# A change to a kernel

A Trainium2 kernel in Tile. Each change is traced through the code before it is run; then its result is given, and at the end why.

## The inputs

From the reference program:

~~~python
D_MODEL = 1024
BATCH = 1
SEQ = 256
DEPTH = 2
GRID_W = 64
CTX_LEN = 256
EPS = 1e-6
NEG_INF = -1e30
POOL_GROUPS = 4
POOL_GROUP_DIM = 128
POOL_DIM = POOL_GROUPS * POOL_GROUP_DIM
POOL_WINDOWS = (2, 4, 8, 16)
HEAD_DIM = 64
N_HEADS = 8
N_KV_HEADS = 2
GQA_GROUP = N_HEADS // N_KV_HEADS
Q_DIM = N_HEADS * HEAD_DIM
KV_DIM = N_KV_HEADS * HEAD_DIM
AB_IN_DIM = POOL_DIM + Q_DIM + 2 * KV_DIM
AB_OUT_DIM = POOL_DIM + Q_DIM
WINDOW = 128
BLOCK = 128
ROPE_THETA = 10000.0
GDN_HEADS = 8
GDN_HEAD_DIM = 128
GDN_DIM = GDN_HEADS * GDN_HEAD_DIM
CONV_K = 5
CHUNK = 64
GDN_IN_DIM = 4 * GDN_DIM + 4 * GDN_HEADS
D_FF = 2816
N_EXPERTS = 8
TOP_K = 2
D_EXPERT = 3584
kernel_name = 'hybrid_pool_swa_gdn_moe_dit'
_drawn_inputs = setup_inputs
def setup_inputs(seed: int = 0) -> dict:
    key = jax.random.key(seed)
    ks = jax.random.split(key, 40)
    f32 = jnp.float32
    D = D_MODEL
    def nrm(i, shape, scale):
        return jax.random.normal(ks[i], shape, f32) * scale
    def gain(i, n):
        return 1.0 + 0.05 * jax.random.normal(ks[i], (n,), f32)
    dt = jnp.exp(jax.random.uniform(ks[27], (2, GDN_HEADS), f32, minval=math.log(1e-3), maxval=math.log(1e-1)))
    dt_bias = dt + jnp.log(-jnp.expm1(-dt))
    return {
        'x': nrm(0, (BATCH, SEQ, D), 1.0),
        'c': nrm(1, (BATCH, D), 1.0),
        'ctx': nrm(2, (BATCH, CTX_LEN, D), 1.0),
        'c_ctx': nrm(3, (D,), 1.0),
        'l0_mod_w': nrm(4, (D, 6 * D), 0.5 * D ** -0.5),
        'l0_mod_b': nrm(5, (6 * D,), 0.02),
        'l0_mix_pre': gain(6, D),
        'l0_mix_post': gain(7, D),
        'l0_ffn_pre': gain(8, D),
        'l0_ffn_post': gain(9, D),
        'l0_w_in': nrm(10, (D, AB_IN_DIM), D ** -0.5),
        'l0_pool_w': nrm(11, (POOL_GROUPS, POOL_GROUP_DIM, POOL_GROUP_DIM), POOL_GROUP_DIM ** -0.5),
        'l0_pool_scale': gain(12, POOL_DIM),
        'l0_sinks': nrm(13, (N_HEADS,), 0.5),
        'l0_w_out': nrm(14, (AB_OUT_DIM, D), AB_OUT_DIM ** -0.5),
        'l0_ffn_w1': nrm(15, (D, D_FF), D ** -0.5),
        'l0_ffn_w3': nrm(16, (D, D_FF), D ** -0.5),
        'l0_ffn_w2': nrm(17, (D_FF, D), D_FF ** -0.5),
        'l1_mod_w': nrm(18, (D, 6 * D), 0.5 * D ** -0.5),
        'l1_mod_b': nrm(19, (6 * D,), 0.02),
        'l1_mix_pre': gain(20, D),
        'l1_mix_post': gain(21, D),
        'l1_ffn_pre': gain(22, D),
        'l1_ffn_post': gain(23, D),
        'l1_w_in': nrm(24, (D, GDN_IN_DIM), D ** -0.5),
        'l1_conv_w': nrm(25, (CONV_K, 3 * GDN_DIM), CONV_K ** -0.5),
        'l1_a_log': jnp.log(jax.random.uniform(ks[26], (2, GDN_HEADS), f32, minval=1.0, maxval=16.0)),
        'l1_dt_bias': dt_bias,
        'l1_out_norm': gain(28, GDN_HEAD_DIM),
        'l1_w_out': nrm(29, (GDN_DIM, D), GDN_DIM ** -0.5),
        'l1_router': nrm(30, (D, N_EXPERTS), D ** -0.5),
        'l1_moe_w1': nrm(31, (N_EXPERTS, D, D_EXPERT), D ** -0.5),
        'l1_moe_w3': nrm(32, (N_EXPERTS, D, D_EXPERT), D ** -0.5),
        'l1_moe_w2': nrm(33, (N_EXPERTS, D_EXPERT, D), D_EXPERT ** -0.5),
    }
def setup_inputs(seed=0):
    import zlib
    import numpy as np
    out = dict(_drawn_inputs(seed))
    spreads = {}
    factors = {'l0_sinks': 8.0, 'l1_mix_post': 2.87, 'l1_ffn_post': 4.36, 'l1_out_norm': 2.668}
    for name, (base, spread) in spreads.items():
        noise = np.random.default_rng([zlib.crc32(name.encode()), seed]).standard_normal(out[name].shape)
        drawn = base * np.exp(spread * noise) if base else spread * noise
        out[name] = jnp.asarray(drawn.astype(out[name].dtype))
    for name, factor in factors.items():
        out[name] = (out[name] * factor).astype(out[name].dtype)
    return out
~~~

## The kernel

This version passes the check below. Parts that the changes do not touch are left out, as marked.

~~~python
import math
from contextlib import ExitStack
import numpy as np
import concourse.bass as bass
import concourse.tile as tile
from concourse import mybir
from concourse._compat import with_exitstack
F32 = mybir.dt.float32
F32R = mybir.dt.float32r
I32 = mybir.dt.int32
AF = mybir.ActivationFunctionType
OP = mybir.AluOpType
AX = mybir.AxisListType
P = 128
D = 1024
KD = D // P
SEQ = 256
CTX = 256
T = SEQ + CTX
EPS = 1e-6
FFB = 22
NE = 8
FE = 3584
NCH = FE // 512
HD = 128
NH = 8
# ... lines 27 to 32 stand in the diff
    parts = {}
    parts["ident"] = np.eye(P)
    sel = np.zeros((P, 2, P))
    for r in range(2):
        sel[p % 32 == r, r, :] = 1.0
    parts["sel"] = sel.reshape(P, -1)
    parts["tri"] = (p[:, None] <= p[None, :]).astype(float)
    parts["trir"] = (p[:, None] >= p[None, :]).astype(float)
    parts["tris"] = (p[:, None] < p[None, :]).astype(float)
    parts["iota"] = np.broadcast_to(p[None, :], (P, P)).astype(float)
    parts["m16"] = ((p[:, None] % 32) // 16 == np.arange(32)[None, :] // 16).astype(float)
    parts["expand"] = np.repeat((p[:, None] // 16 == np.arange(8)[None, :]).astype(float), 16, 1)
    parts["m64"] = ((p[:, None] // 64 == p[None, :] // 64) & (p[:, None] // 16 != p[None, :] // 16)).astype(float)
    parts["id16"] = (p[:, None] % 16 == np.arange(16)[None, :]).astype(float)
    parts["ew"] = np.broadcast_to(np.arange(NE, 0, -1.0)[None, :], (P, NE))
    cols, at = [], 0
    for name, a in parts.items():
# ... lines 50 to 52 left out
        cols.append(a)
    return np.concatenate(cols, 1)
def _mixer_constants():
    half = 32
    inv = np.float32(10000.0) ** (-np.arange(0, half, 2, dtype=np.float32) / np.float32(half))
# ... lines 58 to 61 left out
    for p in range(P):
        d = p % 64
        f = d % 16
        ang = pos[d // 32] * inv[f]
# ... lines 66 to 72 left out
    for g, w in enumerate((2, 4, 8, 16)):
# ... lines 74 to 81 left out
def _layout(i):
# ... lines 83 to 85 left out
    o["ctx"] = a["ctx"][0]
    o["cT"] = np.stack([a["c"][0].reshape(KD, P).T, a["c_ctx"].reshape(KD, P).T], -1)
    for l in ("l0", "l1"):
        o[l + "_mod"] = a[l + "_mod_w"].reshape(2, 4, P, 12, 512).transpose(3, 0, 2, 1, 4).reshape(12, 2, P, 2048)
        o[l + "_modb"] = a[l + "_mod_b"].reshape(12, 512)
        o[l + "_pre"] = np.stack([a[l + "_mix_pre"].reshape(KD, P).T, a[l + "_ffn_pre"].reshape(KD, P).T], 1)
# ... lines 92 to 97 left out
    o["pool_s"] = a["l0_pool_scale"].reshape(4, P).T
# ... lines 99 to 105 left out
    blocks, taps = [], []
    for h0 in range(0, NH, 2):
        for c in (1, 2, 0, 3):
            for h in (h0, h0 + 1):
                at = c * NH * HD + h * HD
                blocks.append(w[:, at:at + HD].reshape(KD, P, HD).transpose(1, 0, 2))
                if c < 3:
                    taps.append(a["l1_conv_w"][:, at:at + HD].T)
    o["w_qkvz"] = np.stack(blocks, 0).reshape(4, 4, 2, P, 1024).transpose(0, 1, 3, 2, 4).reshape(4, 4, P, 2048)
# ... lines 115 to 118 left out
    o["out_norm"] = a["l1_out_norm"].reshape(HD, 1)
# ... lines 120 to 123 left out
    o["moe2"] = a["l1_moe_w2"].reshape(NE, NCH, 2, 2, P, D).transpose(0, 1, 2, 4, 3, 5).reshape(NE, NCH, 2, P, 2048)
    o["w_out1"] = a["l1_w_out"].reshape(4, 2, P, D).transpose(0, 2, 1, 3).reshape(4, P, 2048)
    return {k: np.ascontiguousarray(v) for k, v in o.items()}
class Ctx:
    pass
@with_exitstack
def trunk(ctx, tc, I, out, dbg=None, stop=None):
    nc = tc.nc
    dbg = dbg or {}
    V, S, G, TE = nc.vector, nc.scalar, nc.gpsimd, nc.tensor
    PSUM = bass.MemoryType.PSUM
    cp = ctx.enter_context(tc.tile_pool(name="cp", bufs=1))
    rawp = ctx.enter_context(tc.tile_pool(name="rawp", bufs=4))
    wp = ctx.enter_context(tc.tile_pool(name="wp", bufs=4))
    sp = ctx.enter_context(tc.tile_pool(name="sp", bufs=4))
    pa = ctx.enter_context(tc.tile_pool(name="pa", bufs=4, space=PSUM))
    pb = ctx.enter_context(tc.tile_pool(name="pb", bufs=4, space=PSUM))
    def psA():
        return pa.tile([P, 512], F32, tag="A", name="psA")
    def psB():
        return pb.tile([P, 512], F32, tag="B", name="psB")
    def f(ap):
        return ap.bitcast(F32)
    def dump(name, ap):
        if name in dbg:
# ... lines 149 to 154 left out
        at, n = _CONST_COLS[name]
# ... lines 156 to 161 left out
    for l in ("l0", "l1"):
# ... lines 163 to 166 left out
    for l in ("l0", "l1"):
        colm_ = cp.tile([P, 6, KD, 2], F32, name=f"colm_{l}")
        colm[l] = colm_
    def load(src, pool=None):
        t = (pool or rawp).tile([P, 2048], F32, tag="raw", name="raw")
        nc.sync.dma_start(t, src)
        return t
    def split_w(src, n=1024):
        hi = wp.tile([P, n], F32R, tag="whi", name="whi")
        lo = wp.tile([P, n], F32R, tag="wlo", name="wlo")
        S.activation(hi, src, AF.Copy)
        V.tensor_sub(lo, src, f(hi))
        return hi, lo
    def mm3(ps, ah, al, bh, bl, start, stop):
        TE.matmul(ps, ah, bh, start=start, stop=False)
        TE.matmul(ps, ah, bl, start=False, stop=False)
        TE.matmul(ps, al, bh, start=False, stop=stop)
# ... lines 184 to 186 left out
    S.activation(ce, cT, AF.Exp, scale=-1.0)
    V.tensor_scalar(ce, ce, 1.0, None, op0=OP.add)
# ... lines 189 to 192 left out
    def rstd_of(ss, n, scale):
        r = sp.tile([P, n], F32, tag=f"rstd{n}", name="rstd")
        S.activation(r, ss, AF.Ln, bias=eps, scale=scale)
        S.activation(r, r, AF.Exp, scale=-0.5)
        return r
    def prenorm_row(x_, w2):
        ss = sp.tile([P, 2], F32, tag="ss2", name="ss2")
        xn = []
        for i in range(2):
            xn_ = w2()
            S.activation(xn_, x_[:, i * 512:(i + 1) * 512], AF.Square, accum_out=ss[:, i:i + 1])
            xn.append(xn_)
        st = sp.tile([P, 1], F32, tag="ss", name="ss")
        V.tensor_add(st, ss[:, 0:1], ss[:, 1:2])
        r = rstd_of(st, 1, 1.0 / D)
        for i in range(2):
            V.tensor_scalar(xn[i], x_[:, i * 512:(i + 1) * 512], r, None, op0=OP.mult)
        return xn
    def to_hT(xns, streams, ab, hh, hl, w2, c0=0, keep=None):
        A, B = ab
        n = len(xns) * P
        for k in range(KD):
            ps = psA()
            for t, xn in enumerate(xns):
                TE.transpose(ps[:, t * P:(t + 1) * P], xn[k // 4][:, (k % 4) * P:(k % 4 + 1) * P], ident)
            hf = keep[:, k, :] if keep is not None else w2()[:, :n]
            for r, t0, nt in streams:
                cols = slice(t0 * P, (t0 + nt) * P)
                S.activation(hf[:, cols], ps[:, cols], AF.Identity, bias=B[:, k, r:r + 1], scale=A[:, k, r:r + 1])
            V.tensor_copy(hh[k][:, c0:c0 + n], hf)
            V.tensor_sub(hl[k][:, c0:c0 + n], hf, f(hh[k][:, c0:c0 + n]))
    def post_residual(x_, halves, grow, w2):
        ss = sp.tile([P, 2], F32, tag="ss2", name="ss2")
        tmps = []
        for i, ps in enumerate(halves):
            tmp = w2()
            S.activation(tmp, ps, AF.Square, accum_out=ss[:, i:i + 1])
            tmps.append(tmp)
        st = sp.tile([P, 1], F32, tag="ss", name="ss")
        V.tensor_add(st, ss[:, 0:1], ss[:, 1:2])
        r = rstd_of(st, 1, 1.0 / D)
        for i, ps in enumerate(halves):
            tmp = tmps[i]
            V.scalar_tensor_tensor(tmp, ps, r, grow[i], op0=OP.mult, op1=OP.mult)
# ... lines 237 to 239 left out
    for t in range(2):
        x_ = cp.tile([P, D], F32, name=f"x{t}")
        xt.append(x_)
    hp = ctx.enter_context(tc.tile_pool(name="hp", bufs=2))
    bts = []
    for i in range(2):
        bt_ = cp.tile([P, 512], F32, name=f"bt{i}")
        G.memset(bt_, 0.0)
        bts.append(bt_)
# ... lines 249 to 252 left out
            a_ = hp.tile([P, KD // 2, n], F32R, tag="hh", name="hh")
            b_ = hp.tile([P, KD // 2, n], F32R, tag="hl", name="hl")
# ... lines 255 to 258 left out
    wkp = wk.enter_context(tc.tile_pool(name="wkp", bufs=NW))
    gq = wk.enter_context(tc.tile_pool(name="gq", bufs=2))
    l0 = ExitStack()
# ... lines 262 to 270 left out
    def w2():
        return wkp.tile([P, 512], F32, tag="w2", name="w2")
    def mod_chunk(l, j):
        vec, half = j // 2, j % 2
        raws = [load(I[l + "_mod"][j, s]) for s in range(2)]
        bt = bts[j % 2]
        nc.gpsimd.dma_start(bt[0:2, :], I[l + "_modb"][j:j + 1, :].to_broadcast([2, 512]))
        ps = psB()
        for k in range(KD):
            g = k % 4
            TE.matmul(ps[32 * g:32 * g + 32, :], cs[:, k, :], raws[k // 4][:, g * 512:(g + 1) * 512],
                      start=k < 4, stop=k >= 4, tile_position=(0, 32 * g))
        pt = w2()
        V.tensor_add(pt, ps, bt)
        if vec in (2, 5):
            post = w2()
            src = I[l + "_post"][vec // 3:vec // 3 + 1, half * 512:(half + 1) * 512]
            nc.gpsimd.dma_start(post, src.to_broadcast([P, 512]))
            for r in range(2 if l == "l0" else 1):
                key = (l, vec, r)
                dst = glast[:, half * 512:(half + 1) * 512] if key == ("l1", 5, 0) else w2()
                rows.setdefault(key, []).append(dst)
                ps2 = psB()
                TE.matmul(ps2, sel[:, r, :], pt, start=True, stop=True)
                V.tensor_mul(dst, ps2, post)
        else:
            ps2 = psB()
            for b in range(4):
                TE.transpose(ps2[:, b * P:(b + 1) * P], pt[:, b * P:(b + 1) * P], ident)
            v = ps2.rearrange("p (b j q) -> p b q j", b=4, j=4)[:, :, 0:2, :]
            V.tensor_reduce(colm[l][:, vec, half * 4:(half + 1) * 4, :], v, axis=AX.X, op=OP.add)
            if half == 1 and vec in (1, 4):
                A = cp.tile([P, KD, 2], F32, name=f"A_{l}{vec}")
                pre_b = pre[l][:, vec // 3, :, None].to_broadcast([P, KD, 2])
                V.scalar_tensor_tensor(A, colm[l][:, vec], 1.0, pre_b, op0=OP.add, op1=OP.mult)
                AB[l, vec // 3] = (A, colm[l][:, vec - 1])
    hh, hl = hT_tiles()
    with ExitStack() as mx:
# ... lines 309 to 327 left out
        qT = []
# ... lines 329 to 347 left out
                nx = mp.tile([P, 2, 272], F32, tag="us", name="us", bufs=2)
# ... lines 349 to 367 left out
        for s in range(5):
            raw = load(I["w_in"][s])
            for b in range(2):
                blk = 2 * s + b
                wh, wl = split_w(raw[:, b * 1024:(b + 1) * 1024])
# ... lines 373 to 380 left out
                elif blk == 8:
                    kT = rope(ps)
                else:
# ... lines 384 to 389 left out
                    for t2 in range(2):
                        vr = w2()
# ... lines 392 to 402 left out
        def attend(qt, kv):
# ... lines 404 to 435 left out
            for kt in range(nt):
# ... lines 437 to 442 left out
                else:
                    S.activation(pT, ps, AF.Copy)
                TE.matmul(pv, vrow[2 * (k0 // P + kt) + kv], pT, start=kt == 0, stop=kt == nt - 1)
            for hf_ in range(2):
                rr = slice(64 * hf_, 64 * hf_ + 64)
                src = pv[rr, :].rearrange("p (a b q) -> p a b q", a=2, b=2)[:, :, hf_, :]
                for a in range(2):
                    dh = ch[4 + 2 * kv + a][rr, qt * P:(qt + 1) * P]
                    S.activation(dh, src[:, a, :], AF.Copy)
                    V.tensor_sub(cl[4 + 2 * kv + a][rr, qt * P:(qt + 1) * P], src[:, a, :], f(dh))
        mods = [("l0", j) for j in (4, 5, 6, 7, 8, 9)]
        for qt in range(4):
            for kv in range(2):
# ... lines 456 to 458 left out
                if mods:
                    mod_chunk(*mods.pop(0))
        ys = {}
        for n in range(2):
            for t in range(4):
                ys[t, n] = psA() if n == 0 else psB()
            for s in range(2):
                raw = load(I["w_out"][n, s])
                for q in range(2):
                    wh, wl = split_w(raw[:, q * 1024:(q + 1) * 1024])
                    for kk in range(2):
                        k = 4 * s + 2 * q + kk
                        c = slice(kk * 512, (kk + 1) * 512)
                        for t in range(4):
                            tt = slice(t * P, (t + 1) * P)
                            mm3(ys[t, n], ch[k][:, tt], cl[k][:, tt], wh[:, c], wl[:, c], k == 0, k == KD - 1)
        for t in (2, 3, 0, 1):
            post_residual(xt[t], [ys[t, 0], ys[t, 1]], rows["l0", 2, 0 if t < 2 else 1], w2)
    for t in range(4):
        dump(f"xa{t}", xt[t])
    with ExitStack() as fx:
        fp = fx.enter_context(tc.tile_pool(name="fp", bufs=1))
# ... lines 481 to 484 left out
        to_hT([xns[t] for t in range(4)], [(0, 0, 2), (1, 2, 2)], AB["l0", 1], fh, fl, w2)
        gT = [[], []]
        mods = [("l0", 10), ("l0", 11)] + [("l1", j) for j in (0, 1, 2, 3, 6, 7, 8, 9)]
        for fb in range(FFB):
            raw = load(I["ffn13"][fb])
            ps = []
            for i in range(2):
                wh, wl = split_w(raw[:, i * 1024:(i + 1) * 1024])
                p_ = psA()
                for k in range(KD):
                    c = slice(k * P, (k + 1) * P)
                    mm3(p_, wh[:, c], wl[:, c], fh[k][:, :], fl[k][:, :], k == 0, k == KD - 1)
                ps.append(p_)
            sg = fp.tile([P, T], F32, tag="sg", name="sg", bufs=2)
            S.activation(sg, ps[0], AF.Silu)
            for half in range(2):
                if fb % 2 == 0:
                    gT[half].append(w2())
                hs = slice(half * SEQ, (half + 1) * SEQ)
                V.tensor_mul(gT[half][-1][:, (fb % 2) * SEQ:(fb % 2 + 1) * SEQ], sg[:, hs], ps[1][:, hs])
            if mods and fb % 2 == 1:
                mod_chunk(*mods.pop(0))
    def ffn_down(half):
        acc = {}
        for t in range(2):
            for n in range(2):
                acc[t, n] = psA()
        for s in range(FFB // 2):
# ... lines 513 to 515 left out
            S.activation(gh, gT[half][s], AF.Copy)
            V.tensor_sub(gl, gT[half][s], f(gh))
            for q in range(2):
                fb = 2 * s + q
                wh, wl = split_w(raw[:, q * 1024:(q + 1) * 1024])
                for t in range(2):
                    for n in range(2):
                        tt = slice(q * SEQ + t * P, q * SEQ + (t + 1) * P)
                        c = slice(n * 512, (n + 1) * 512)
                        mm3(acc[t, n], gh[:, tt], gl[:, tt], wh[:, c], wl[:, c], fb == 0, fb == FFB - 1)
            yield
        for t in range(2):
            post_residual(xt[2 * half + t], [acc[t, 0], acc[t, 1]], rows["l0", 5, half], w2)
    def stream_hT(half, ps_of):
        xns = [prenorm_row(xt[2 * half + t], w2) for t in range(2)]
        A, B = AB["l1", 0]
        hi = hp.tile([P, KD, SEQ], F32R, tag="hh", name="jh")
        lo = hp.tile([P, KD, SEQ], F32R, tag="hl", name="jl")
        for k2 in range(KD // 2):
            ps = ps_of()
            hf = w2()
            for j in range(2):
                k = 2 * k2 + j
                for t in range(2):
                    TE.transpose(ps[:, (2 * j + t) * P:(2 * j + t + 1) * P],
                                 xns[t][k // 4][:, (k % 4) * P:(k % 4 + 1) * P], ident)
                c = slice(j * SEQ, (j + 1) * SEQ)
                S.activation(hf[:, c], ps[:, c], AF.Identity, bias=B[:, k, half:half + 1], scale=A[:, k, half:half + 1])
            hs = hi[:, 2 * k2:2 * k2 + 2, :].rearrange("p k t -> p (k t)")
            S.activation(hs, hf, AF.Copy)
            V.tensor_sub(lo[:, 2 * k2:2 * k2 + 2, :].rearrange("p k t -> p (k t)"), hf, f(hs))
        return hi, lo
    for _ in ffn_down(1):
        pass
    hid = {1: stream_hT(1, psB)}
    l0.close()
# ... lines 552 to 562 stand in the diff
    nc.gpsimd.dma_start(alog.rearrange("p d t h -> p (d t h)"), I["a_log"].to_broadcast([P, 16]))
    dtb = lp.tile([P, 2, NH], F32, name="dtb")
    nc.gpsimd.dma_start(dtb.rearrange("p d h -> p (d h)"), I["dt_bias"].to_broadcast([P, 16]))
    onorm = lp.tile([P, 1], F32, name="onorm")
    nc.gpsimd.dma_start(onorm, I["out_norm"])
    V.tensor_scalar(onorm, onorm, 0.5, None, op0=OP.mult)
    mhalf = lp.tile([P, 16], F32, name="mhalf")
    V.memset(mhalf, -0.5)
    ones = lp.tile([P, P], F32, name="ones")
    V.memset(ones, 1.0)
    S.activation(alog, alog, AF.Exp)
    raw = rawp.tile([P, 2048], F32, tag="raw", name="raw")
    nc.sync.dma_start(raw[:, :256], I["w_ab"])
    abh = lp.tile([P, 256], F32R, name="abh")
    abl = lp.tile([P, 256], F32R, name="abl")
    S.activation(abh, raw[:, :256], AF.Copy)
# ... lines 579 to 583 left out
    def col(i):
        return slice(i * P, (i + 1) * P)
    def decays(half):
        jh, jl = hid[half]
        ps = psB()
        for k in range(KD):
            c = slice(k * 32, (k + 1) * 32)
            mm3(ps[0:32, 0:SEQ], abh[:, c], abl[:, c], jh[:, k, :], jl[:, k, :], k == 0, k == KD - 1)
        abT = w2()
        S.activation(abT[0:32, 0:SEQ], ps[0:32, 0:SEQ], AF.Copy)
        ps = psB()
        for t in range(2):
            TE.transpose(ps[:, t * 32:(t + 1) * 32], abT[0:32, col(t)], ident[0:32, 0:32])
        ab_ps = ps[:, 0:64].rearrange("p (t d c h) -> p d c t h", t=2, d=2, c=2)
        def small(name):
            return lp.tile([P, 2, 2, NH], F32, name=f"{name}{half}")
        ab2 = lp.tile([P, 2, 2, 2, NH], F32, tag="ab2", name="ab2")
        for d in range(2):
            V.tensor_add(ab2[:, d, 0], ab_ps[:, d, 0], dtb[:, d, None, :].to_broadcast([P, 2, NH]))
            V.tensor_copy(ab2[:, d, 1], ab_ps[:, d, 1])
        sgn = lp.tile([P, 2, 2, 2, NH], F32, tag="sgn", name="sgn")
        fl5 = lambda ap: ap.rearrange("p d c t h -> p (d c t h)")
        V.scalar_tensor_tensor(fl5(sgn), fl5(ab2), -1.0, fl5(ab2), op0=OP.mult, op1=OP.max)
        S.activation(sgn, sgn, AF.Exp, scale=-1.0)
        S.activation(sgn, sgn, AF.Ln, bias=1.0)
        gg = lp.tile([P, 2, 2, NH], F32, tag="gg", name="gg")
        lnb = lp.tile([P, 2, 2, NH], F32, tag="lnb", name="lnb")
        for d in range(2):
            V.scalar_tensor_tensor(gg[:, d], ab2[:, d, 0], 0.0, sgn[:, d, 0], op0=OP.max, op1=OP.add)
            V.scalar_tensor_tensor(lnb[:, d], ab2[:, d, 1], 0.0, sgn[:, d, 1], op0=OP.min, op1=OP.subtract)
            V.scalar_tensor_tensor(gg[:, d], gg[:, d], -1.0, alog[:, d].to_broadcast([P, 2, NH]),
                                   op0=OP.mult, op1=OP.mult)
        ps = psB()
# ... lines 617 to 620 left out
        g = Ctx()
        g.gam, g.nlb, g.cd, g.eg, g.neg_eg, g.bed = (small(n) for n in ("gam", "nlb", "cd", "eg", "neg_eg", "bed"))
        tot = lp.tile([P, 2, 2, NH], F32, tag="tot", name="tot")
# ... lines 624 to 627 left out
        V.tensor_scalar(g.neg_eg, g.eg, -1.0, None, op0=OP.mult)
        V.tensor_sub(g.nlb, g.gam, lnb)
        V.tensor_sub(g.bed, tot, g.nlb)
        S.activation(g.bed, g.bed, AF.Exp)
        return g
    def blocks(p_, c, half, ps_of):
        jh, jl = hid[half]
        raw = load(I["w_qkvz"][p_, c])
        ps = ps_of()
        for h in range(2):
            wh, wl = split_w(raw[:, h * 1024:(h + 1) * 1024])
# ... lines 639 to 648 stand in the diff
            S.activation(o[:, s], ps[:, s], AF.Copy, scale=convw[:, blk, 2:3])
            for j in (0, 1, 3, 4):
                sh = j - 2
# ... lines 652 to 667 stand in the diff
        G.tensor_tensor(ss, ss, mhalf[:, 0:4], op=OP.pow)
        V.tensor_tensor(dst.rearrange("p (t c) -> p t c", t=4), ps.rearrange("p (t c) -> p t c", t=4),
                        ss[:, :, None].to_broadcast([P, 4, HD]), op=OP.mult)
    def turned(src, ps_of):
        ps = ps_of()
        for i in range(4):
            TE.transpose(ps[:, col(i)], src[:, col(i)], ident)
# ... lines 675 to 699 stand in the diff
            TE.matmul(ps[:, col(i)], lhsT(i), rhs(i), start=True, stop=True)
        return ps
    def ht(h, t):
        return col(2 * h + t)
    dh = lambda ap: ap.rearrange("p (d s) -> p d s", d=2)
    def scores(u):
        g = decay[u.half]
        h0 = 2 * u.p
        u.P, u.QK = [], []
        for t in range(2):
            e = w2()
            ps = psB()
            for i in range(4):
                d, h = i // 2, i % 2
                TE.transpose(ps[:, col(i)], g.gam[:, d, t, h0 + h:h0 + h + 1].to_broadcast([P, P]), ident)
            for i in range(4):
# ... lines 716 to 726 stand in the diff
                    s = slice(256 * d, 256 * d + 256)
                    G.affine_select(dst[:, s].rearrange("p (h i) -> p h i", h=2),
                                    e[:, s].rearrange("p (h i) -> p h i", h=2), pattern=[[0, 2], [sg, P]],
                                    compare_op=op, fill=0.0, base=0, channel_multiplier=-sg)
# ... lines 731 to 741 stand in the diff
        N = 2 * n
        Pc = w2()[:, :N * 32].rearrange("p (n d h c) -> p n d h c", d=2, h=2, c=32)
        Pcf = Pc.rearrange("p n d h c -> p (n d h) c")
        for j, u in enumerate(us):
            for t in range(2):
                for q in range(4):
                    r = slice(32 * q, 32 * q + 32)
                    V.tensor_copy(Pcf[r, 8 * j + 4 * t:8 * j + 4 * t + 4, :],
                                  u.P[t][r, :].rearrange("p (s i) -> p s i", s=4)[:, :, 32 * q:32 * q + 32])
        V.tensor_mul(Pcf, Pcf, m16[:, None, :].to_broadcast([P, N, 32]))
        X = w2()
        Y = w2()
        half = lambda a, i: a[:, i * 256:i * 256 + N * 16].rearrange("p (n d s) -> p n d s", d=2, s=32)
        flat = lambda a, i: a[:, i * 256:i * 256 + N * 16].rearrange("p (n c) -> p n c", c=16)
        sh = lambda a, i: a[:, i * 256:i * 256 + N * 16].rearrange("p (n d h c) -> p n d h c", d=2, h=2, c=16)
        V.tensor_add(sh(X, 1)[:, :, 0, :, ::-1], Pc[:, :, 0, :, 0:16], Pc[:, :, 0, :, 16:32])
        V.tensor_add(sh(X, 0)[:, :, 1], Pc[:, :, 1, :, 0:16], Pc[:, :, 1, :, 16:32])
        V.stream_shuffle(half(X, 0)[:, :, 0], half(X, 1)[:, :, 0], rev16)
        V.tensor_copy(flat(Y, 0), id16[:, None, :].to_broadcast([P, N, 16]))
        Pd, Yc, Bc = flat(X, 0), flat(Y, 0), flat(Y, 1)
        for s in range(15):
            m = s + 1
# ... lines 764 to 775 stand in the diff
            G.tensor_tensor(Ye[:, d * 256:d * 256 + 256].rearrange("p (s b c) -> p s b c", s=2, b=8), src,
# ... lines 777 to 795 stand in the diff
        a, b = slice(0, 64), slice(64, 128)
        s4 = lambda ap: ap.rearrange("p (s i) -> p s i", s=4)
# ... lines 798 to 803 stand in the diff
            TE.matmul(ps[o, i * P:i * P + 64], Pt[r, i, o], s4(X2)[r, i, r], start=True, stop=True)
# ... lines 805 to 824 stand in the diff
            tt = (step, 1 - step)
            tile_ = lambda i: (i % 2, tt[i // 2])
            if st is None:
# ... lines 828 to 851 stand in the diff
                    src = ps5[:, 256 * d:256 * d + 256]
                    if step == 0:
                        S.activation(ot, src, AF.Copy)
                    else:
                        V.tensor_add(ot, ot, src)
                    for h in range(2):
                        V.scalar_tensor_tensor(ot[:, col(h)], ps4[:, col(2 * d + h)], g.eg[:, d, tt[d], h0 + h:h0 + h + 1],
                                               ot[:, col(h)], op0=OP.mult, op1=OP.add)
            if not last:
                ps3 = mm_heads(lambda i: u.kr[:, ht(*tile_(i))], lambda i: vs[:, col(i)])
                sn = w2()
                if st is None:
                    S.activation(sn, ps3, AF.Copy)
                else:
                    for i in range(4):
                        h, t = tile_(i)
# ... lines 868 to 924 stand in the diff
            acc[t, n] = psA()
    for s in range(4):
        raw = load(I["w_out1"][s])
        for q in range(2):
            k = 2 * s + q
            wh, wl = split_w(raw[:, q * 1024:(q + 1) * 1024])
# ... lines 931 to 937 stand in the diff
        dump(f"xc{t}", xt[t])
    l1.close()
    if stop == "l1":
        return
    wk.close()
    mo = ctx.enter_context(tc.tile_pool(name="mo", bufs=1))
    rw2 = ctx.enter_context(tc.tile_pool(name="rw2", bufs=2))
    tm = ctx.enter_context(tc.tile_pool(name="tm", bufs=4))
# ... lines 946 to 949 left out
    A1, B1 = AB["l1", 1]
# ... lines 951 to 953 left out
    for t in range(2):
        xn = prenorm_row(xt[t], m2)
        xns.append(xn)
        for i in range(2):
            s = slice(i * 512, (i + 1) * 512)
            S.activation(xnh[:, t, s], xn[i], AF.Copy)
            V.tensor_sub(xnl[:, t, s], xn[i], f(xnh[:, t, s]))
    lg_ps = psB()
    for k in range(KD):
        ps = psA()
        for t in range(2):
            TE.transpose(ps[:, col(t)], xns[t][k // 4][:, (k % 4) * P:(k % 4 + 1) * P], ident)
        hf = mo.tile([P, SEQ], F32, tag="hf", name="hf", bufs=2)
        S.activation(hf, ps[:, :SEQ], AF.Identity, bias=B1[:, k, 0:1], scale=A1[:, k, 0:1])
# ... lines 968 to 970 left out
    ps = psB()
# ... lines 972 to 975 left out
    ewb = C("ew")[:, None, :].to_broadcast([P, 2, NE])
    ohs, vals = [], []
    cur = lg
    for r in range(2):
        v_ = mo.tile([P, 2], F32, name=f"v{r}")
        V.tensor_reduce(v_, cur, axis=AX.X, op=OP.max)
        eq = mo.tile([P, 2, NE], F32, name=f"eq{r}")
        V.tensor_tensor(eq, cur, v_[:, :, None].to_broadcast([P, 2, NE]), op=OP.is_equal)
        V.tensor_mul(eq, eq, ewb)
        w_ = mo.tile([P, 2], F32, name=f"w{r}")
        V.tensor_reduce(w_, eq, axis=AX.X, op=OP.max)
        V.tensor_tensor(eq, eq, w_[:, :, None].to_broadcast([P, 2, NE]), op=OP.is_equal)
        ohs.append(eq)
        vals.append(v_)
        if r == 0:
            nx = mo.tile([P, 2, NE], F32, name="lg2")
            keep = mo.tile([P, 2, NE], F32, name="keep")
            V.tensor_scalar(keep, eq, -1.0, 1.0, op0=OP.mult, op1=OP.add)
            V.tensor_mul(nx, lg, keep)
            V.scalar_tensor_tensor(nx, eq, -3e38, nx, op0=OP.mult, op1=OP.add)
# ... lines 996 to 1000 left out
    V.tensor_scalar(g1, e2, 1.0, None, op0=OP.add)
# ... lines 1002 to 1006 left out
    V.tensor_mul(comb, ohs[0], g1[:, :, None].to_broadcast([P, 2, NE]))
    V.tensor_mul(ohs[1], ohs[1], e2[:, :, None].to_broadcast([P, 2, NE]))
# ... lines 1009 to 1011 left out
    ps = psB()
# ... lines 1013 to 1018 left out
    V.scalar_tensor_tensor(pos, picked, -4096.0, ps[:, 0:2 * NE].rearrange("p (t e) -> p t e", t=2),
                           op0=OP.mult, op1=OP.add)
    V.tensor_scalar(pos, pos, 4096.0, None, op0=OP.add)
    most = mo.tile([P, 1], F32, name="most")
    V.tensor_reduce(most, ps[:, 2 * NE:3 * NE], axis=AX.X, op=OP.max)
# ... lines 1024 to 1028 left out
    for t in range(2):
        y_ = mo.tile([P, D], F32, name=f"yacc{t}")
        G.memset(y_, 0.0)
        yacc.append(y_)
    iota = C("iota")
    def route(cols, base):
        n = len(cols)
        oh = mo.tile([P, 2, 2, P], F32R, tag="oh", name="oh", bufs=2)
        width = P if base else CAP
        if n < 2 or width < P:
            V.tensor_scalar(oh.rearrange("p t e s -> p (t e s)"), cst[:, 0:4 * P], 0.0, None, op0=OP.mult)
        for i, c in enumerate(cols):
            for t in range(2):
                V.tensor_scalar(oh[:, t, i, :width], iota[:, :width], float(base), c(pos, t), op0=OP.add, op1=OP.is_equal)
        xh = hp.tile([P, KD, 2, P], F32R, tag="hh", name="xh")
        xl = hp.tile([P, KD, 2, P], F32R, tag="hl", name="xl")
# ... lines 1045 to 1055 left out
        ps = psB()
# ... lines 1057 to 1066 left out
    def expert(w, i, routed, gain):
        xh, xl, oT = routed
        y = [psB(), psB()]
        for c in range(NCH):
            h1, h3 = psA(), psA()
            for kh in range(2):
                raw1 = slab(w("moe1", c, kh))
                raw3 = slab(w("moe3", c, kh))
                for q in range(2):
                    for raw_, ps in ((raw1, h1), (raw3, h3)):
                        wh, wl = split_w(raw_[:, q * 1024:(q + 1) * 1024])
# ... lines 1078 to 1091 left out
            for fh_ in range(2):
                raw_ = slab(w("moe2", c, fh_))
                for q in range(2):
                    b = 2 * fh_ + q
                    wh, wl = split_w(raw_[:, q * 1024:(q + 1) * 1024])
# ... lines 1097 to 1100 left out
        yh_ = mo.tile([P, D], F32R, tag="yh", name="yh_", bufs=1)
        yl_ = mo.tile([P, D], F32R, tag="yl", name="yl_", bufs=1)
# ... lines 1103 to 1115 left out
    for p_ in range(NE // 2):
# ... lines 1117 to 1146 left out
~~~

## The check

Each version is built for the chip and then run in the instruction-level simulator with its race detector on. The run must end, and the outputs must be finite and agree with the reference within bounds. A version can fail by a data race, a semaphore race, a deadlock, NaN or inf, wrong values, a read of memory that it has not written, or a refusal by the build. The simulator fills memory that was never written with NaN and refuses most reads of bytes that still belong to an earlier tile. Tile gives a tile its slot at its first write; tiles of one tag take their slots in the order in which the code first writes them, while other ready work may be reordered; a deadlock over slots is found when the kernel is built. The race detector takes semaphore waits and drains, with what follows from them, as order. Queue order serves between TensorE's matmuls and transposes, except in the row-tile case below; on another engine it does not order a compute instruction's write after an earlier compute instruction's read, whatever the distance. It also counts as data races, when nothing orders them, two engines on one PSUM bank and 32-partition quadrant, reads included; two matmuls from different row tiles of one tiling mode into one bank and quadrant; and two Pool instructions in which different Q7 cores both read or both write the same 16 partitions, the cores being counted from each operand's start partition. A wait on an engine's compute instruction covers its earlier compute instructions. Most reads of SBUF or PSUM bytes last written under another tensor's name are refused, padding included.

## Change 1, to the kernel above

~~~diff
--- before.py
+++ after.py
@@ -27,6 +27,7 @@
 BIG = 1e30
 CAP = 128
 NW = 28
+NU = 8
 _CONST_COLS = {}
 def _constants():
     p = np.arange(P)
@@ -552,11 +553,24 @@
     if stop == "l0":
         return
     down = ffn_down(0)
-    def fill(n):
-        for _ in range(n):
-            next(down, None)
+    def weave(main, steps, *others):
+        done = [0] * len(others)
+        for i, _ in enumerate(main):
+            for j, (g_, n) in enumerate(others):
+                while done[j] * steps < n * (i + 1):
+                    done[j] += 1
+                    next(g_, None)
+                    yield
+            yield
+    def run(*gens):
+        for g_ in gens:
+            for _ in g_:
+                pass
     l1 = ExitStack()
     lp = l1.enter_context(tc.tile_pool(name="lp", bufs=1))
+    up = l1.enter_context(tc.tile_pool(name="up", bufs=NU))
+    def u2():
+        return up.tile([P, 512], F32, tag="u2", name="u2")
     convw = lp.tile([P, 24, 5], F32, name="convw")
     nc.gpsimd.dma_start(convw, I["conv"])
     alog = lp.tile([P, 2, 1, NH], F32, name="alog")
@@ -639,10 +653,11 @@
             for k in range(KD):
                 s = slice(k * P, (k + 1) * P)
                 mm3(ps[:, h * SEQ:(h + 1) * SEQ], wh[:, s], wl[:, s], jh[:, k, :], jl[:, k, :], k == 0, k == KD - 1)
-        return ps
+            yield ps
     def conv_rows(p_, c, half, ps_of):
-        ps = blocks(p_, c, half, ps_of)
-        o = w2()
+        for ps in blocks(p_, c, half, ps_of):
+            yield
+        o = u2()
         for h in range(2):
             s = slice(h * SEQ, (h + 1) * SEQ)
             blk = 6 * p_ + 2 * c + h
@@ -652,16 +667,17 @@
                 a, b = h * SEQ + max(0, -sh), (h + 1) * SEQ - max(0, sh)
                 V.scalar_tensor_tensor(o[:, a:b], ps[:, a + sh:b + sh], convw[:, blk, j:j + 1], o[:, a:b],
                                        op0=OP.mult, op1=OP.add)
-        th = w2()
+            yield
+        th = u2()
         S.activation(th, o, AF.Tanh, scale=0.5)
         V.scalar_tensor_tensor(o, th, 1.0, o, op0=OP.add, op1=OP.mult)
         ps = ps_of()
         for i in range(4):
             TE.transpose(ps[:, col(i)], o[:, col(i)], ident)
-        return ps
+        yield ps
     def unit_rows(ps, dst, scale):
         ss = sp.tile([P, 4], F32, tag="ss4", name="ss4")
-        sq = w2()
+        sq = u2()
         S.activation(sq, ps, AF.Square)
         V.tensor_reduce(ss, sq.rearrange("p (t c) -> p t c", t=4), axis=AX.X, op=OP.add)
         V.tensor_scalar(ss, ss, 4.0 * EPS, scale, op0=OP.add, op1=OP.mult)
@@ -675,25 +691,38 @@
         dst = w2()
         S.activation(dst, ps, AF.Copy)
         return dst
-    def project(p_, half, ps_of):
-        u = Ctx()
-        u.p, u.half = p_, half
-        u.kr = w2()
-        unit_rows(conv_rows(p_, 0, half, ps_of), u.kr, 1.0)
-        u.kT = turned(u.kr, ps_of)
-        ps = conv_rows(p_, 1, half, ps_of)
-        u.vr = w2()
-        S.activation(u.vr, ps, AF.Copy, scale=0.5)
+    def project(us, half, ps_of):
+        for u in us:
+            for ps in conv_rows(u.p, 0, half, ps_of):
+                yield
+            u.kr = w2()
+            unit_rows(ps, u.kr, 1.0)
+            yield
+            u.kT = turned(u.kr, ps_of)
+            yield
+        for u in us:
+            for ps in conv_rows(u.p, 1, half, ps_of):
+                yield
+            u.vr = w2()
+            S.activation(u.vr, ps, AF.Copy, scale=0.5)
+            yield
+            if half == 0:
+                for ps in conv_rows(u.p, 2, half, ps_of):
+                    yield
+                q_ = u2()
+                unit_rows(ps, q_, float(HD))
+                yield
+                u.qT = turned(q_, ps_of)
+                yield
         if half == 0:
-            q_ = w2()
-            unit_rows(conv_rows(p_, 2, half, ps_of), q_, float(HD))
-            u.qT = turned(q_, ps_of)
-            ps = blocks(p_, 3, half, ps_of)
-            th = w2()
-            S.activation(th, ps, AF.Tanh, scale=0.5)
-            u.gate = w2()
-            V.scalar_tensor_tensor(u.gate, th, 1.0, ps, op0=OP.add, op1=OP.mult)
-        return u
+            for u in us:
+                for ps in blocks(u.p, 3, half, ps_of):
+                    yield
+                th = u2()
+                S.activation(th, ps, AF.Tanh, scale=0.5)
+                u.gate = w2()
+                V.scalar_tensor_tensor(u.gate, th, 1.0, ps, op0=OP.add, op1=OP.mult)
+                yield
     def mm_heads(lhsT, rhs):
         ps = psB()
         for i in range(4):
@@ -716,11 +745,6 @@
                 d, h = i // 2, i % 2
                 S.activation(e[:, col(i)], ps[:, col(i)], AF.Relu, bias=g.nlb[:, d, t, h0 + h:h0 + h + 1], scale=-1.0)
             S.activation(e, e, AF.Exp, scale=-1.0)
-            kk = psB()
-            for h in range(2):
-                TE.matmul(kk[:, col(h)], u.kT[:, ht(h, t)], u.kT[:, ht(h, t)], start=True, stop=True)
-                if u.half == 0:
-                    TE.matmul(kk[:, col(2 + h)], u.kT[:, ht(h, t)], u.qT[:, ht(h, t)], start=True, stop=True)
             def masked(dst, op):
                 for d in range(2):
                     sg = 1 - 2 * d
@@ -731,11 +755,22 @@
             if u.half == 0:
                 qk = w2()
                 masked(qk, OP.is_ge)
-                V.tensor_mul(dh(qk), dh(qk), kk[:, None, 256:512].to_broadcast([P, 2, 256]))
                 u.QK.append(qk)
             masked(e, OP.is_gt)
+            u.P.append(e)
+            yield
+            kk = psB()
+            for h in range(2):
+                TE.matmul(kk[:, col(h)], u.kT[:, ht(h, t)], u.kT[:, ht(h, t)], start=True, stop=True)
             V.tensor_mul(dh(e), dh(e), kk[:, None, 0:256].to_broadcast([P, 2, 256]))
-            u.P.append(e)
+            yield
+    def read_scores(u):
+        for t in range(2):
+            kk = psB()
+            for h in range(2):
+                TE.matmul(kk[:, col(h)], u.kT[:, ht(h, t)], u.qT[:, ht(h, t)], start=True, stop=True)
+            V.tensor_mul(dh(u.QK[t]), dh(u.QK[t]), kk[:, None, 0:256].to_broadcast([P, 2, 256]))
+            yield
     rev16 = [16 * (i // 16) + 15 - i % 16 for i in range(32)]
     def eliminate(us):
         n = 4 * len(us)
@@ -764,12 +799,14 @@
             V.stream_shuffle(Bc[:, :, 0:m], Yc[:, :, 0:m], [16 * (i // 16) + s for i in range(32)])
             V.tensor_mul(Bc[:, :, 0:m], Bc[:, :, 0:m], Pd[:, :, s:s + 1].to_broadcast([P, N, m]))
             V.tensor_sub(Yc[:, :, 0:m], Yc[:, :, 0:m], Bc[:, :, 0:m])
+            if s % 3 == 2:
+                yield
         V.stream_shuffle(half(Y, 1)[:, :, 0], half(Y, 0)[:, :, 0], rev16)
         for j, u in enumerate(us):
             u.Y = [(sh(Y, 1)[:, 2 * j + t, 0], sh(Y, 0)[:, 2 * j + t, 1]) for t in range(2)]
     def inverse(u, t):
         Pt = u.P[t].rearrange("p (s i) -> p s i", s=4)
-        Ye = w2()
+        Ye = u2()
         for d in range(2):
             src = u.Y[t][d]
             src = (src[:, :, ::-1] if d == 0 else src)[:, :, None, :].to_broadcast([P, 2, 8, 16])
@@ -777,19 +814,23 @@
                             expand[:, None, :, :].to_broadcast([P, 2, 8, 16]), op=OP.mult)
         Po = w2()
         G.tensor_tensor(Po.rearrange("p (s i) -> p s i", s=4), Pt, m64[:, None, :].to_broadcast([P, 4, P]), op=OP.mult)
+        yield
         ps = psB()
         for i in range(4):
             TE.transpose(ps[:, col(i)], Ye[:, col(i)], ident)
-        X = w2()
+        X = u2()
         S.activation(X, ps, AF.Copy)
+        yield
         ps = mm_heads(lambda i: Po[:, col(i)], lambda i: X[:, col(i)])
         Gs = X
         S.activation(Gs, ps, AF.Copy)
         H = Ye
         for it in range(3):
+            yield
             ps = mm_heads(lambda i: Gs[:, col(i)], lambda i: H[:, col(i)])
-            H = Po if it % 2 == 0 else w2()
+            H = Po if it % 2 == 0 else u2()
             V.tensor_sub(H, Ye, ps)
+        yield
         ps = psB()
         for i in range(4):
             TE.transpose(ps[:, col(i)], H[:, col(i)], ident)
@@ -798,6 +839,7 @@
         X2 = Gs
         S.activation(s4(X2)[a, 0:2, 0:64], s4(ps)[a, 0:2, 0:64], AF.Copy)
         S.activation(s4(X2)[b, 2:4, 64:128], s4(ps)[b, 2:4, 64:128], AF.Copy)
+        yield
         ps = psB()
         for i in range(4):
             r, o = (a, b) if i < 2 else (b, a)
@@ -805,20 +847,22 @@
         G2 = Ye
         S.activation(s4(G2)[b, 0:2, 0:64], s4(ps)[b, 0:2, 0:64], AF.Copy, scale=-1.0)
         S.activation(s4(G2)[a, 2:4, 0:64], s4(ps)[a, 2:4, 0:64], AF.Copy, scale=-1.0)
+        yield
         ps = psB()
         for i in range(4):
             r, o = (a, b) if i < 2 else (b, a)
             TE.matmul(ps[r, i * P:i * P + 64], G2[o, i * P:i * P + 64], s4(H)[o, i, o], start=True, stop=True)
         V.tensor_copy(s4(H)[a, 0:2, b], s4(ps)[a, 0:2, 0:64])
         V.tensor_copy(s4(H)[b, 2:4, a], s4(ps)[b, 2:4, 0:64])
-        return H
+        u.T[t] = H
+        yield
     state = {}
     def scan(u):
         g = decay[u.half]
         h0 = 2 * u.p
         lat = u.half == 0
         st = state.get(u.p)
-        Ti = [inverse(u, t) for t in range(2)]
+        Ti = u.T
         if lat:
             u.o = [w2() for _ in range(2)]
         for step in range(2):
@@ -828,24 +872,27 @@
                 rv = lambda i: u.vr[:, ht(*tile_(i))]
             else:
                 ps = mm_heads(lambda i: u.kT[:, ht(*tile_(i))], lambda i: st[:, col(i)])
-                r = w2()
+                r = u2()
                 for i in range(4):
                     h, t = tile_(i)
                     V.scalar_tensor_tensor(r[:, col(i)], ps[:, col(i)], g.neg_eg[:, i // 2, t, h0 + h:h0 + h + 1],
                                            u.vr[:, ht(h, t)], op0=OP.mult, op1=OP.add)
                 rv = lambda i: r[:, col(i)]
+                yield
             ps = mm_heads(lambda i: Ti[tile_(i)[1]][:, col(i)], rv)
             last = lat and step == 1
             if not last:
-                vs = w2()
+                vs = u2()
                 for d in range(2):
                     s = slice(256 * d, 256 * d + 256)
                     V.tensor_tensor(vs[:, s].rearrange("p (h c) -> p h c", h=2), ps[:, s].rearrange("p (h c) -> p h c", h=2),
                                     g.bed[:, d, tt[d], h0:h0 + 2, None].to_broadcast([P, 2, HD]), op=OP.mult)
+            yield
             if lat:
-                y = w2()
+                y = u2()
                 S.activation(y, ps, AF.Copy)
                 ps4 = mm_heads(lambda i: u.qT[:, ht(*tile_(i))], lambda i: st[:, col(i)])
+                yield
                 ps5 = mm_heads(lambda i: u.QK[tt[i // 2]][:, col(i)], lambda i: y[:, col(i)])
                 for d in range(2):
                     ot = u.o[tt[d]][:, 0:256]
@@ -868,57 +915,84 @@
                         V.scalar_tensor_tensor(sn[:, col(i)], st[:, col(i)], g.cd[:, i // 2, t, h0 + h:h0 + h + 1],
                                                ps3[:, col(i)], op0=OP.mult, op1=OP.add)
                 st = sn
+            yield
         state[u.p] = st
-    yh = lp.tile([P, KD, SEQ], F32R, name="yh")
-    yl = lp.tile([P, KD, SEQ], F32R, name="yl")
+    yhl = []
     def gated(u):
         ss = sp.tile([P, 4], F32, tag="ss4", name="ss4")
-        sq = w2()
+        sq = u2()
         for t in range(2):
             S.activation(sq[:, t * 256:t * 256 + 256], u.o[t][:, 0:256], AF.Square)
         V.tensor_reduce(ss, sq.rearrange("p (t c) -> p t c", t=4), axis=AX.X, op=OP.add)
         V.tensor_scalar(ss, ss, 1.0 / HD, EPS, op0=OP.mult, op1=OP.add)
         G.tensor_tensor(ss, ss, mhalf[:, 0:4], op=OP.pow)
-        on = w2()
+        if not yhl:
+            yhl.append(hp.tile([P, KD, SEQ], F32R, tag="hh", name="yh"))
+            yhl.append(hp.tile([P, KD, SEQ], F32R, tag="hl", name="yl"))
+        yh, yl = yhl
+        yield
+        on = u2()
         ps = psB()
         for t in range(2):
             for h in range(2):
                 i = 2 * t + h
                 S.activation(on[:, col(i)], u.o[t][:, col(h)], AF.Copy, scale=ss[:, i:i + 1])
                 TE.transpose(ps[:, ht(h, t)], on[:, col(i)], ident)
-        y = w2()
+        y = u2()
         V.scalar_tensor_tensor(y, ps, onorm, u.gate, op0=OP.mult, op1=OP.mult)
         hs = yh[:, 2 * u.p:2 * u.p + 2, :].rearrange("p k t -> p (k t)")
         S.activation(hs, y, AF.Copy)
         V.tensor_sub(yl[:, 2 * u.p:2 * u.p + 2, :].rearrange("p k t -> p (k t)"), y, f(hs))
+        yield
+    def chain(us):
+        for u in us:
+            yield from scores(u)
+        yield from eliminate(us)
+        a, b = us
+        def inv(u):
+            u.T = {}
+            for _ in zip(inverse(u, 0), inverse(u, 1)):
+                yield
+        def rest(u):
+            if u.half == 0:
+                yield from read_scores(u)
+            yield from scan(u)
+            if u.half == 0:
+                yield from gated(u)
+        yield from inv(a)
+        yield from weave(inv(b), 10, (rest(a), 10))
+        yield from rest(b)
+    def quad(i, half):
+        us = []
+        for p_ in (2 * i, 2 * i + 1):
+            u = Ctx()
+            u.p, u.half = p_, half
+            us.append(u)
+        return us
+    def prepare():
+        yield from down
+        hid[0] = stream_hT(0, psA)
+        yield
+        decay[0] = decays(0)
+        yield
+    def gates():
+        for m in (4, 5, 10, 11):
+            mod_chunk("l1", m)
+            yield
     decay = {1: decays(1)}
-    us = []
-    for p_ in range(4):
-        us.append(project(p_, 1, psB))
-        fill(1)
-        scores(us[-1])
-        if p_ % 2:
-            eliminate(us[-2:])
-            fill(1)
-            for u in us[-2:]:
-                scan(u)
-                fill(1)
-    fill(99)
-    hid[0] = stream_hT(0, psA)
+    q0, q1 = quad(0, 1), quad(1, 1)
+    run(weave(project(q0, 1, psB), 20, (down, 2)))
+    run(weave(chain(q0), 40, (project(q1, 1, psB), 26), (down, 4)))
+    prep = prepare()
+    run(weave(chain(q1), 30, (prep, 8)), prep)
     for t in range(4):
         dump(f"xb{t}", xt[t])
-    decay[0] = decays(0)
-    us = []
-    mods = [("l1", j) for j in (4, 5, 10, 11)]
-    for p_ in range(4):
-        us.append(project(p_, 0, psA))
-        scores(us[-1])
-        if p_ % 2:
-            eliminate(us[-2:])
-            for u in us[-2:]:
-                scan(u)
-                gated(u)
-                mod_chunk(*mods.pop(0))
+    l0, l1_ = quad(0, 0), quad(1, 0)
+    run(project(l0, 0, psA))
+    second = project(l1_, 0, psA)
+    run(weave(chain(l0), 50, (second, 60)), second)
+    gt = gates()
+    run(weave(chain(l1_), 50, (gt, 4)), gt)
     acc = {}
     for t in range(2):
         for n in range(2):
@@ -931,7 +1005,7 @@
             for t in range(2):
                 for n in range(2):
                     c = slice(n * 512, (n + 1) * 512)
-                    mm3(acc[t, n], yh[:, k, col(t)], yl[:, k, col(t)], wh[:, c], wl[:, c], k == 0, k == KD - 1)
+                    mm3(acc[t, n], yhl[0][:, k, col(t)], yhl[1][:, k, col(t)], wh[:, c], wl[:, c], k == 0, k == KD - 1)
     for t in range(2):
         post_residual(xt[t], [acc[t, 0], acc[t, 1]], rows["l1", 2, 0], w2)
     for t in range(2):
~~~

### Trace

1. The diff, in order.
   - `NU = 8`. `weave`/`run` replace `fill`. Pool `up`, tag `u2`, has 8 SBUF slots of [128, 512] F32.
   - `blocks`, `conv_rows` and `project` become generators. Their short-lived tiles move from `w2` (28 slots) to `u2`.
   - `scores` defers its `kk` product. `read_scores` takes the QK product, in a psB bank.
   - `eliminate`, `inverse`, `scan` and `gated` gain yields. `inverse` stores `u.T[t]`.
   - `yh`/`yl` move from `lp` to pool `hp`, tags `hh`/`hl` (2 slots each).
   - `chain`, `quad`, `prepare` and `gates` drive the work. The last matmuls read `yhl`.

2. Names. `l0, l1_ = quad(0, 0), quad(1, 0)` rebinds `l0`, an ExitStack whose `l0.close()` has already run. `l1.close()` still sees the stack, because the second quad is called `l1_`. This closes.

3. Does `ps` leave the generators as the right object? `blocks` yields `ps` after each head. `conv_rows` consumes both, yields None twice, then once per head of the convolution, then `yield ps`: 5 items. `for ps in conv_rows(...): yield` therefore ends with the transposed bank. In `blocks`, head 1's `start` clears the bits of the bank, but head 0's group is complete by then, so its data stays. This closes.

4. Tags `hh`/`hl`: `jh` of half 1 and `jh` of half 0 take the two slots. `yh` is third and needs the half-1 slot. The last reads of that tile are in `project(q1, 1, psB)`, earlier in code than any `gated`. The slot comes free, and it still holds bytes written under `jh`. That matters if any part of `yh` is left unwritten.

5. Counting the generators. `inverse` yields after Po (1), after X (2), three times in the loop (5), before the transposes (6), after X2 (7), after G2 (8) and at the end (9). `inv` zips two of these, so it gives 9 items. When the tenth pull ends the zip, `inverse(u, 1)` has already set `u.T[1]`. Both inverses are complete.

6. `rest(u)` for half 1: with `st is None` the first step yields 2, the second yields 3, so 5 in all and a sixth `next` sets `state[u.p] = st`. Under `weave(inv(b), 10, (rest(a), 10))` the condition is `done * 10 < 10 * (i + 1)`, one `next` per item of `inv(b)`. At i=0 done becomes 1, at i=4 it is 5, at i=8 (the last) it is 9. Nine covers six, so half 1 is whole.

7. `rest(u)` for half 0: `read_scores` yields 2. `scan` has `st` set, so each step yields after `r`, after `vs`, after `ps4` and at the end: 4 per step, 8 in all. `gated` yields 2. That is 12 yields, yet the weave still gives nine `next` calls. Call 2 ends `read_scores`, call 6 ends step 0, and calls 7, 8, 9 stop after `r`, after `ps`, and after `ps4` of step 1.

8. Does anything resume `rest(a)`? `weave` ends when `main` ends and never drains `others`. `chain` goes on with `yield from rest(b)`. The generator object exists only inside the tuple. The outer drains, `run(..., second)` and `run(..., gt)`, name other generators. So for `a` in half 0, the second step's `ps5`, its add into `ot`, and all of `gated(a)` are never traced.

9. Consequence. `quad(0, 0)` has a with p=0, and `quad(1, 0)` has a with p=2. `gated` alone writes `yh[:, 2 * u.p:2 * u.p + 2, :]` and the same part of `yl`. Only p=1 and p=3 run it, writing k=2,3 and k=6,7. `yhl` itself exists, since `gated(b)` creates it. The output loop runs `mm3(acc[t, n], yhl[0][:, k, col(t)], ...)` for every k; s=0, q=0 gives k=0. Those bytes were never written under `yh`; by step 4 they were last written under `jh`. No schedule supplies a writer.

10. Could the build meet a slot cycle earlier? In `w2` at the start of the q0 chain: `gT[0]` holds 8 after three down steps, the l0 rows 2, and q0's kr, kT, vr 6, so 16. Four P tiles, one tile of q1 and three in `eliminate` bring it to about 24 of 28. No cycle here.

11. The tight point is `chain(l0)`. Four states, ten project tiles, four P, four QK, four tiles of the second project and Y make 27, and the two Po make 29. But `gated(a)` is gone, so `u.gate` of a has no reader and is released after its write: 28. Later `vr` of the second project may wait for a's P tiles, which come free without any new `w2` tile. Y comes free at the second Ye of b, before b's second Po.

12. Round 6 of the inner weave needs qT, vr, `u.o[0]`, `u.o[1]` and `sn`. The step-0 `ps5` frees a's two QK and `ps3` frees its kr. Since step 1's add is missing, each `u.o` tile is finished after its step-0 use and passes its slot on. The printed lines show no cycle, though the margin is nil.

13. `u2` at its fullest: two Ye, two X, two H, `vs`, one project `o` fill 8, and `y` is the ninth. The next `it` step reads H and writes Po, needing psB only. The unread `ps` and `ps4` hold two of four banks, so it proceeds and frees H. This resolves.

14. PSUM: `down` holds the four psA banks while projects of half 1 use psB. `stream_hT(0, psA)` follows `yield from down`, and half-0 projects use psA after it. No two tiles share a bank.

15. Weighing: the missing `gated(a)` is certain on every schedule, and the first k of the output projection reads bytes without a writer. A slot cycle in `chain(l0)` is the rival, met at build, but the count just fits. The forecast is a refused read of `yh` bytes never written under that name.

Verdict before the run: it reads memory that it has not written, or goes out of bounds (chance of passing: 4 in 100).

### Result

The version deadlocked.

~~~text
DeadlockException: Deadlock detected!
Tile w2_7690 (needed by I-7691, InstTensorTensor from kernel.py::816) is waiting for a slot of tag 'w2' (without tag= or offset=, a tile's tag is its name) of pool 'wkp' (bufs=28); all of that tag's slots are held by w2_5411, w2_5664, w2_6297, w2_6394, w2_6477, w2_6490, w2_6570, w2_6583, w2_6663, w2_6756, w2_6836, w2_6929, w2_7055, w2_7068, w2_7153, w2_7175, w2_7186, w2_7191, w2_7208, w2_7241, w2_7252, w2_7359, w2_7372, w2_7455, w2_7460, w2_7507, w2_7680, w2_7685.
Tile raw_8629 (needed by I-8630, InstDMACopy from kernel.py::173) is waiting for a slot of tag 'raw' (without tag= or offset=, a tile's tag is its name) of pool 'rawp' (bufs=4); all of that tag's slots are held by raw_8303, raw_8305, raw_8458, raw_8460.
If the tiles on a line above must be live at the same time, raise bufs= for their tag or give some of them another tag.
  line 1217, in kernel: with tile.TileContext(nc) as tc:
~~~

## Trying a fix

w2_7690 is the second Po of b in chain(l0). Counting ids, the 28 holders are four states; nine project tiles of a and b, a's gate being gone; four QK; two P of b; two Po of a; b's first Po, w2_7685; and six of `second`: 7191, 7208, 7359, 7372, 7507, 7680. At w2_7685, Y made it 29 in program order; step 11 trusted reordering. The raw line follows later. `(second, 60)` sets this off: 27 of its items run before inv(b). Raising NW needs space that no printed line vouches for, so `second` must run later. Steps 7 to 9 hold too: `rest(a)` is dropped after nine calls. It must be drained, which keeps a's gate and o tiles alive, so the weave rate has to leave room for them.

~~~diff
--- before.py
+++ after.py
@@ -961,5 +961,7 @@
                 yield from gated(u)
         yield from inv(a)
-        yield from weave(inv(b), 10, (rest(a), 10))
+        rest_a = rest(a)
+        yield from weave(inv(b), 10, (rest_a, 10))
+        yield from rest_a
         yield from rest(b)
     def quad(i, half):
@@ -991,5 +993,5 @@
     run(project(l0, 0, psA))
     second = project(l1_, 0, psA)
-    run(weave(chain(l0), 50, (second, 60)), second)
+    run(weave(chain(l0), 50, (second, 10)), second)
     gt = gates()
     run(weave(chain(l1_), 50, (gt, 4)), gt)
~~~

Without `second`, chain(l0) peaks at 25 w2 tiles in eliminate and 26 when the first scan step writes o and sn. At the new rate `second` adds none at the first point and two at the other, so at most 28 of 28. The u2 peak is 8 of 8: Ye, X and H in pairs, vs and y, while `second` holds none. Draining writes every k of yh. Exact w2 and u2 counts and untested later code remain the risks. Chance of passing: 77 in 100.

The patched version passed the check.

The pass confirms that the two hunks together clear the build and give right values; neither was run alone, and the patched version was not run on a chip. It cures the fault. `second` keeps less overlap: the chain's 55 items now pull 11 of its 46, the rest run afterwards. "so `second` must run later" says more than the run shows, which is only that running it later suffices here. Why `w2_7175` was still listed is unexplained.

## Why change 1 failed

By the checker's statement, tiles of one tag are first written in code order, each into a free slot. If every such write finds one in program order, no reordering is needed.

Before the change no later pair's `project` was woven into the chain, so none of its tiles competed with `inverse`.

A generator whose driver stops calling `next` leaves the rest of its body untraced. Earlier, `scan` and `gated` were plain calls and ran whole.

On a chip. The build stops while the instructions are being ordered, so no program exists and nothing reaches a chip.

On a chip. The build stops while the instructions are being ordered, so no program exists and nothing reaches a chip.

The trace in hindsight. Step 11 visited the right place and closed it wrongly. It counted "four tiles of the second project" and said Y and the P tiles would free enough. It assumed that pace without stepping `while done[j] * steps < n * (i + 1)`. With 60 against 50, 22 chain items precede `inv(b)`: eight from `scores`, five from `eliminate`, nine from `inv(a)`. The project then holds two tiles more than the four counted: `vr`, which the step named, and `qT`, which it left out.

"the margin is nil" in step 12 should have left the point open. Its "The printed lines show no cycle" and step 15's "the count just fits" are false with step 11's closing. Steps 12 and 13 reason about rounds that the build never completed.

Steps 7 to 9 named a second fault, which stands in the code. Its effect was never run alone. The patched version removes it by draining the generator. Step 15 ranked it ahead of a fault found at build.

To carry over. When generators are woven over a shared tile tag, step the weave's ratio to the tightest first write and list every holder there. Do not let a count that fits only by reordering close the point. Then check that every generator handed to the weave is drained.
